# A change to a kernel

A Trainium2 kernel in raw Bass. Each change is traced through the code before it is run; then its result is given, and at the end why.

## The inputs

From the reference program:

~~~python
D_MODEL = 1024
BATCH = 1
SEQ = 512
DEPTH = 1
DEC_BATCH = 1
DEC_SEQ = 64
PAST_LEN = 512
CHUNK = 64
N_META = 16
HEAD_DIM = 64
A_HEADS = 4
B_HEADS = 8
A_WIDTH = A_HEADS * 2 * HEAD_DIM
B_WIDTH = B_HEADS * HEAD_DIM
MIX_WIDTH = A_WIDTH + B_WIDTH
QKV_WIDTH = 3 * MIX_WIDTH
ROT_DIM = HEAD_DIM // 4
ROPE_THETA = 500000.0
Q_BLOCK = 128
N_KEYS = 128
N_EXPERTS = N_KEYS * N_KEYS
PEER_HEADS = 8
PEER_TOPK = 16
D_KEY = 256
TOKEN_BLOCK = 256
EPS = 1e-6
NEG_BIG = -1e30
kernel_name = 'hybrid_diffattn_stickbreak_peer_stream'
_drawn_inputs = setup_inputs
def setup_inputs(seed: int = 0) -> dict:
    key = jax.random.key(seed)
    ks = jax.random.split(key, 19)
    nrm = lambda k, shape, scale=1.0: jax.random.normal(k, shape, jnp.float32) * scale
    t_cache = N_META + PAST_LEN
    return {
        'x_prompt': nrm(ks[0], (BATCH, SEQ, D_MODEL)),
        'x_sample': nrm(ks[1], (DEC_BATCH, DEC_SEQ, D_MODEL)),
        'cache_a_k': nrm(ks[2], (DEPTH, DEC_BATCH, t_cache, A_HEADS, 2 * HEAD_DIM)),
        'cache_a_v': nrm(ks[3], (DEPTH, DEC_BATCH, t_cache, A_HEADS, 2 * HEAD_DIM)),
        'cache_b_k': nrm(ks[4], (DEPTH, DEC_BATCH, t_cache, B_HEADS, HEAD_DIM)),
        'cache_b_v': nrm(ks[5], (DEPTH, DEC_BATCH, t_cache, B_HEADS, HEAD_DIM)),
        'meta_tokens': nrm(ks[6], (N_META, D_MODEL)),
        'g_attn': 1.0 + nrm(ks[7], (DEPTH, D_MODEL), 0.02),
        'w_qkv': nrm(ks[8], (DEPTH, D_MODEL, QKV_WIDTH), D_MODEL ** -0.5),
        'diff_lambda': nrm(ks[9], (DEPTH, 4, HEAD_DIM), 0.1),
        'a_norm_g': 1.0 + nrm(ks[10], (DEPTH, 2 * HEAD_DIM), 0.02),
        'b_norm_g': 1.0 + nrm(ks[11], (DEPTH, HEAD_DIM), 0.02),
        'w_o': nrm(ks[12], (DEPTH, MIX_WIDTH, D_MODEL), MIX_WIDTH ** -0.5),
        'g_ffn': 1.0 + nrm(ks[13], (DEPTH, D_MODEL), 0.02),
        'w_peer_q': nrm(ks[14], (DEPTH, D_MODEL, PEER_HEADS * D_KEY), D_MODEL ** -0.5),
        'peer_sub_keys': nrm(ks[15], (DEPTH, 2, N_KEYS, D_KEY // 2), (D_KEY // 2) ** -0.5),
        'peer_u': nrm(ks[16], (DEPTH, N_EXPERTS, D_MODEL), D_MODEL ** -0.5),
        'peer_v': nrm(ks[17], (DEPTH, N_EXPERTS, D_MODEL), PEER_HEADS ** -0.5),
        'g_final': 1.0 + nrm(ks[18], (D_MODEL,), 0.02),
    }
def setup_inputs(seed=0):
    import zlib
    import numpy as np
    out = dict(_drawn_inputs(seed))
    spreads = {}
    factors = {'diff_lambda': 3.393,
     'a_norm_g': 3.286,
     'b_norm_g': 3.03,
     'g_ffn': 8.462,
     'g_final': 8.307}
    for name, (base, spread) in spreads.items():
        noise = np.random.default_rng([zlib.crc32(name.encode()), seed]).standard_normal(out[name].shape)
        drawn = base * np.exp(spread * noise) if base else spread * noise
        out[name] = __import__('jax').numpy.asarray(drawn.astype(out[name].dtype))
    for name, factor in factors.items():
        out[name] = (out[name] * factor).astype(out[name].dtype)
    return out
~~~

## The kernel

This version passes the check below. Parts that the changes do not touch are left out, as marked.

~~~python
from contextlib import ExitStack
import numpy as np
import concourse.bass as bass
from concourse import mybir
F32 = mybir.dt.float32
F32R = mybir.dt.float32r
U32 = mybir.dt.uint32
ALU = mybir.AluOpType
ACT = mybir.ActivationFunctionType
AX_X = mybir.AxisListType.X
P = 128
D = 1024
KC = D // P
N_META, SEQ, DEC, PAST = 16, 512, 64, 512
HD = 64
AH, BH = 4, 8
KP = N_META + SEQ
T = KP + DEC
TQ = SEQ + DEC
HQ = TQ // 2
HT = T // 2
# ... lines 22 to 24 left out
SCALE = HD ** -0.5
# ... lines 26 to 46 left out
HR = 6
HOT_AHEAD = 4
HEADS, TOPK = 8, 16
PAIRS = HEADS * TOPK
assert U3_TILES == 14 and Q_PER % GR == 0 and BATCH_PER % 2 == 0 and Q_PER % HR == 0 and RT_TILES * RT_TOK == TQ == G_BATCH * G_TOK
C_ID, C_TRI, C_ONE, C_SEL, C_ROT, C_MASK, C_NEG, C_IOTA = (P * n for n in range(8))
# ... lines 53 to 59 stand in the diff
PK = [0, 1, 2, 3, 4]
K_ROWS = [128, 128, 128, 128, 80]
Q_FROM = [0, 112, 240, 368, 496]
P_OFF = [0, 512, 912, 1184, 1584]
# ... lines 64 to 72 left out
NA = 5 * AH
A_SHAPE = [(P, i + 1, 16) for i in range(4)] + [(64, 4, 80)]
GROUPS = [
    [("s", kt, S_OFF[kt] - 1328, 64) for kt in range(4)] + [("p", 4, 256, 16), ("s", 4, 272, 64)],
    [("p", 3, 272, 144), ("p", 2, 0, 272)],
# ... lines 78 to 84 stand in the diff
    with ExitStack() as ctx:
        base = [16512]
        def at(name, shape, dt, off):
            return nc.alloc_sbuf_tensor_at(name, shape, dt, offset=off)
        def fixed(name, shape, dt=F32):
            n = 4 * int(np.prod(shape[1:]))
# ... lines 91 to 93 left out
            return at(name, shape, dt, off)
        def sem(name):
            return ctx.enter_context(nc.semaphore(name))
        xh = fixed("xh", [P, KC, T])
        cst = fixed("cst", [P, C_W])
# ... lines 99 to 109 left out
        region = base[0]
        assert region <= 229344 - 121472
        off = region
# ... lines 113 to 117 left out
        off += 4096
        v_cache = at("v_cache", [P, 4, 1024], F32, off)
        norm_off = off
        off += 4 * 4096
# ... lines 122 to 133 stand in the diff
        log_lo = at("log_lo", [P, 2, B_COLS], F32R, off)
        off += 2 * B_COLS * 4
        t_abs = at("t_abs", [P, 3, 512], F32, off)
# ... lines 137 to 139 left out
        assert off <= region
        prob = at("prob", [P, 3, 512], F32, region + 8 * T * 4)
# ... lines 142 to 146 left out
        off = region
        q_t = at("q_t", [P, 16, TQ], F32, off)
# ... lines 149 to 158 left out
        off += 16 * TQ * 4
# ... lines 160 to 169 left out
        act_st = at("act_st", [P, 2, TQ], F32, off)
        off += 2 * TQ * 4
# ... lines 172 to 176 left out
        rt_t = at("rt_t", [P, 4, TQ], F32, region + 16 * TQ * 4)
        g_hi = at("g_hi", [P, RT_TILES, PAIRS], F32R, region + 16 * TQ * 4 + 9216)
        g_lo = at("g_lo", [P, RT_TILES, PAIRS], F32R, region + 16 * TQ * 4 + 9216 + 3072)
        gexp = at("gexp", [P, RT_TILES, PAIRS], F32, region + 16 * TQ * 4 + 9216 + 6144)
        gsum = at("gsum", [P, 2, RT_TILES * HEADS], F32, region + 16 * TQ * 4 + 9216 + 9216)
        hot_off = region + 16 * TQ * 4 + 9216
# ... lines 183 to 186 left out
        off = region
        m1_hi = at("m1_hi", [P, KC, TQ], F32R, off)
        off += KC * TQ * 4
        m1_lo = at("m1_lo", [P, KC, TQ], F32R, off)
        off += KC * TQ * 4
        g_in = at("g_in", [P, 2, G_BATCH, KC, G_TOK], F32, off)
        off += 2 * KC * TQ * 4
        act_in = at("act_in", [P, 2, 4, TQ], F32, off)
        off += 2 * 4 * TQ * 4
        gated = at("gated", [P, 2, TQ], F32, off)
        off += 2 * TQ * 4
        assert off <= 229344
        y_st = at("y_st", [P, KC, TQ], F32, region)
# ... lines 200 to 211 stand in the diff
        w_split = sem("w_split")
        half_done = sem("half_done")
        free_qkv, free_wo, free_pq = sem("free_qkv"), sem("free_wo"), sem("free_pq")
        free_u, free_v = sem("free_u"), sem("free_v")
        norm_sems = {n: {k: sem(f"{n}_{k}") for k in ("sq", "sum", "std", "rs", "x", "hi", "lo")}
                     for n in ("n1", "nm", "n2", "nf")}
        vt_done, vt_taken = sem("vt_done"), sem("vt_taken")
        q_scaled, cos_done = sem("q_scaled"), sem("cos_done")
        rot_done, rope_step, rope_done = sem("rot_done"), sem("rope_step"), sem("rope_done")
        lam_in_s = sem("lam_in_s")
        prep_done, lam_step, lam_exp = sem("prep_done"), sem("lam_step"), sem("lam_exp")
        ks_ready = sem("ks_ready")
        b_z, b_abs, b_exp, b_ln, b_log = sem("b_z"), sem("b_abs"), sem("b_exp"), sem("b_ln"), sem("b_log")
        b_raw, b_pos, b_hi, b_lo, b_consts = sem("b_raw"), sem("b_pos"), sem("b_hi"), sem("b_lo"), sem("b_consts")
        b_cum, b_prob, b_av, b_out = sem("b_cum"), sem("b_prob"), sem("b_av"), sem("b_out")
        a_s, a_max, a_neg, a_prob = sem("a_s"), sem("a_max"), sem("a_neg"), sem("a_prob")
        a_step, a_w, a_t, a_wt, a_o, a_out = (sem("a_step"), sem("a_w"), sem("a_t"), sem("a_wt"), sem("a_o"),
                                              sem("a_out"))
        kv_stored, ak_stored = sem("kv_stored"), sem("ak_stored")
        subk_in, sc_done, sc_taken = sem("subk_in"), sem("sc_done"), sem("sc_taken")
        cur_ready, top_read, r_step, routed_s = sem("cur_ready"), sem("top_read"), sem("r_step"), sem("routed_s")
        route_held = sem("route_held")
        g_step, g_exped, g_split = sem("g_step"), sem("g_exped"), sem("g_split")
        rt_done, rt_taken = sem("rt_done"), sem("rt_taken")
        act_stored = [sem("act_stored0"), sem("act_stored1")]
        rtb_ready = sem("rtb_ready")
        hot_ready, hot_used, gm_taken = sem("hot_ready"), sem("hot_used"), sem("gm_taken")
        hot_j_ready, hot_held = sem("hot_j_ready"), sem("hot_held")
        g_stored = [sem("g_stored0"), sem("g_stored1")]
        g_in_s = [sem("g_in0"), sem("g_in1")]
        act_in_s = [sem("act_in0"), sem("act_in1")]
        v_prod, v_hi, v_lo = sem("v_prod"), sem("v_hi"), sem("v_lo")
        y_stored = sem("y_stored")
        block = ctx.enter_context(nc.Block())
        MULT, ADD, SUB = ALU.mult, ALU.add, ALU.subtract
# ... lines 247 to 254 left out
        def groups_of(u, half=None):
            return [q for m in range(48) if half is None or m // 24 == half for q in groups_at(u, m)]
        @block.sync
        def _(sp):
# ... lines 259 to 261 left out
            sp.dma_start(cst[:], consts).then_inc(consts_in, 16)
            sp.dma_start(gn[:], gains).then_inc(consts_in, 16)
            for c in range(KC):
                sp.dma_start(xh[:, c], x_t[:, c]).then_inc(x_in[c], 16)
            def load_tile(n, slot):
                sp.wait_ge(w_split, n + 1)
                sp.dma_start(raw[:, slot], w_tiles[bass.ds(n * P, P), :]).then_inc(raw_in[slot], 16)
# ... lines 269 to 332 left out
            for c in range(KC):
                sp.wait_ge(norm_sems["nf"]["x"], c + 1)
# ... lines 335 to 337 left out
        def _(pool):
            pool.dma_start(lam_in[:], lam_p.partition_broadcast(P)).then_inc(lam_in_s, 16)
            pool.dma_start(tab[:], tables).then_inc(tables_in, 16)
            pool.dma_start(k_cache[:, :, 0:KP], cache_k).then_inc(caches_in, 16)
            pool.wait_ge(norm_sems["n1"]["lo"], KC)
            pool.dma_start(v_cache[:], cache_v).then_inc(caches_in, 16)
            pool.wait_ge(free_qkv, 4 + 2 * N_QKV)
            pool.dma_start(vs_t[:, :, 0:N_META], cache_vt).then_inc(caches_in, 16)
# ... lines 346 to 349 left out
            for c in range(8):
                pool.wait_ge(rot_done, c + 1)
                nc.gpsimd.tensor_tensor(qkv[:, c, :], qkv[:, c, :], tab[:, 0, :], MULT).then_inc(cos_done, 1)
# ... lines 353 to 359 stand in the diff
            pool.dma_start(subk[:], sub_keys).then_inc(subk_in, 16)
            pool.wait_ge(rt_taken, RT_TILES)
            pool.sem_inc(hot_j_ready, 18)
            with pool.Fori(0, U2_ITERS) as it:
                for q in range(Q_PER):
# ... lines 365 to 368 left out
                    nc.gpsimd.tensor_tensor(
                        hot_j[:, q % HR], eq_j[:, q % 3].unsqueeze(1).broadcast_to((P, 2, 4, P)),
                        rt_b[:, nb % 2, 2:4, 4 * qq:4 * qq + 4].unsqueeze(3).broadcast_to((P, 2, 4, P)),
                        MULT).then_inc(hot_j_ready, 1)
        @block.tensor
        def _(pe):
            pe.sem_inc(half_done, 4)
            def tile(n, slot, k, free, hi, lo, col, width, after=None, chunk=None):
                pe.wait_ge(w_split, n + 3)
                for h in range(2):
# ... lines 379 to 381 left out
                    for kc in range(KC):
                        if chunk is not None and h == 0:
                            chunk(kc)
                        for w, x in ((w_hi, hi), (w_hi, lo), (w_lo, hi)):
                            mm = nc.tensor.matmul(ps[:, 2 * slot + h, 0:width], w[:, slot, kc, :],
                                                  x[:, kc, c0:c0 + width], start=(m == 0), stop=(m == 23))
                            m += 1
                            if m == 24:
# ... lines 390 to 408 stand in the diff
                    tile(n, u % 2, n, free_qkv, m0_hi, m0_lo, 0, HT, chunk=split_of("n1"))
            pe.wait_ge(free_qkv, 4 + 2 * N_QKV)
            for k in range(8):
# ... lines 412 to 414 left out
                nc.tensor.matmul(ps[:, b, 0:512], rot, qkv[:, k, 0:512], start=True, stop=True)
                nc.tensor.matmul(ps[:, b + 1, 0:T - 512], rot, qkv[:, k, 512:T],
                                 start=True, stop=True).then_inc(rot_done, 1)
                for i in range(12 * k // 8, 12 * (k + 1) // 8):
# ... lines 419 to 424 left out
                    for c in range(4):
# ... lines 426 to 430 left out
                        mm = nc.tensor.transpose(ps[0:rows, i % 4, c * P:(c + 1) * P], src, ident)
                    mm.then_inc(vt_done, 1)
            pe.wait_ge(vt_taken, 12)
            pe.wait_ge(q_scaled, 1)
            def qk(h, kind, kt, dst, start):
# ... lines 436 to 443 left out
                return nc.tensor.matmul(dst, k, q, start=start, stop=True, skip_group_check=True)
            def b_sums(idx):
# ... lines 446 to 448 left out
                def add(lhs, rhs, rows, o, n):
                    return nc.tensor.matmul(ps[0:rows, idx % 6, o:o + n], lhs, rhs, start=False, stop=True,
                                            skip_group_check=True)
                if u == 0:
                    for lg in (log_hi, log_lo):
                        for k2 in range(4, 0, -1):
                            r2 = K_ROWS[k2]
                            rhs = lg[0:r2, hp, S_OFF[k2]:S_OFF[k2] + 64].unsqueeze(1).broadcast_to((r2, k2, 64))
# ... lines 457 to 459 left out
                    mm = add(ident_r[0:80, 0:80], negm_r[0:80, 0:80], 80, 256, 80)
                else:
                    for _, kt, o, n in GROUPS[u]:
# ... lines 463 to 467 left out
                        nm, m0 = (P - 16, 16) if kt == 0 else (P, 0)
                        mm = add(ident_r[:], negm_r[:, m0:m0 + nm], P, o, nm)
                mm.then_inc(b_cum, 1)
            def b_values(idx):
# ... lines 472 to 477 left out
                for kind, kt, o, n in GROUPS[u]:
# ... lines 479 to 485 left out
                    mm = nc.tensor.matmul(dst, v, prob[0:rows, idx % 3, o:o + n], start=start, stop=True,
                                          skip_group_check=True)
                mm.then_inc(b_av, 1)
            pe.wait_ge(b_consts, 1)
            for s in range(4 * BH + B_LAG + 2):
                if s < 4 * BH:
# ... lines 492 to 495 left out
                    for k, (kind, kt, o, n) in enumerate(GROUPS[s % 4]):
                        mm = qk(s // 4, kind, kt, ps[0:K_ROWS[kt], s % 6, o:o + n], k == 0)
                    mm.then_inc(b_z, 1)
# ... lines 499 to 502 left out
            pe.wait_ge(b_out, BH)
            pe.wait_ge(ks_ready, 1)
            def a_scores(idx):
                h, i = idx // 5, idx % 5
                for m in range(2):
# ... lines 508 to 515 left out
                    for b0 in range(0, w, 512):
                        n = min(512, w - b0)
                        mm = nc.tensor.matmul(ps[0:rows, 2 * m + b0 // 512, 0:n], q, keys[:, b0:b0 + n],
                                              start=True, stop=True)
                    mm.then_inc(a_s, 1)
            def a_transpose(idx):
# ... lines 522 to 526 left out
                for kt in range(full):
                    nc.tensor.transpose(ps[:, 4, kt * rows:(kt + 1) * rows], w_a[0:rows, idx % 2, kt * P:(kt + 1) * P],
                                        ident[0:rows, 0:rows])
                nc.tensor.transpose(ps[0:part, 5, 0:rows], w_a[0:rows, idx % 2, full * P:full * P + part],
                                    ident[0:rows, 0:rows]).then_inc(a_t, 1)
            def a_values(idx):
# ... lines 533 to 537 left out
                for kt in range(full + 1):
# ... lines 539 to 544 left out
                    mm = nc.tensor.matmul(ps[:, 6 + idx % 2, 0:rows], v, wt, start=(kt == 0), stop=(kt == full))
                mm.then_inc(a_o, 1)
            a_scores(0)
            for idx in range(NA + 1):
                if idx + 1 < NA:
                    a_scores(idx + 1)
                if idx >= 1:
                    a_values(idx - 1)
# ... lines 553 to 568 stand in the diff
                pe.wait_ge(norm_sems["nm"]["lo"], kc + 1)
            for c in range(3):
                nm_factors(c)
# ... lines 572 to 580 stand in the diff
                         chunk=split_of("n2"))
            pe.wait_ge(free_pq, 4 + 2 * N_PQ)
            pe.wait_ge(subk_in, 16)
            for i in range(RT_TILES * 4):
# ... lines 585 to 587 left out
                for j in range(4):
                    hp = 4 * b + j
                    mm = nc.tensor.matmul(ps[0:RT_TOK, 4 + i % 4, j * P:(j + 1) * P],
                                          q_t[:, hp, t * RT_TOK:(t + 1) * RT_TOK], subk[:, hp % 2, :],
                                          start=True, stop=True)
                mm.then_inc(sc_done, 1)
            with pe.Fori(0, RT_TILES) as it:
                for u in range(U1_PER):
                    n = it * U1_PER + u
                    tile(n + B_U, u % 2, n, free_u, m0_hi, m0_lo, 0, HQ)
            for u in range(MID_TILES):
                n = U1_TILES + u
                tile(n + B_U, u % 2, n, free_u, m0_hi, m0_lo, 0, HQ)
            pe.wait_ge(g_split, 2)
            for t in range(RT_TILES):
                if t >= 2:
                    pe.wait_ge(rt_taken, t - 1)
                for k, src in enumerate((routed[0:RT_TOK, t, 0, :], routed[0:RT_TOK, t, 1, :],
                                         g_hi[0:RT_TOK, t, :].bitcast(F32), g_lo[0:RT_TOK, t, :].bitcast(F32))):
                    mm = nc.tensor.transpose(ps[:, 4 + t % 2, k * RT_TOK:(k + 1) * RT_TOK], src,
                                             ident[0:RT_TOK, 0:RT_TOK])
                mm.then_inc(rt_done, 1)
            pe.sem_inc(hot_used, HR)
            with pe.Fori(0, U2_ITERS) as it:
                def scatter(q):
# ... lines 613 to 616 left out
                    for t in range(4):
                        dst = ps[:, 4 + q % GR, t * P:(t + 1) * P]
                        nc.tensor.matmul(dst, hot_i[:, q % HR, t, :], hot_j[:, q % HR, 0, t, :],
                                         start=True, stop=False)
                        mm = nc.tensor.matmul(dst, hot_i[:, q % HR, t, :], hot_j[:, q % HR, 1, t, :],
                                              start=False, stop=True)
                    mm.then_inc(hot_used, 1)
                for u in range(U2_PER):
                    n = it * U2_PER + (B_U2 + u)
                    tile(n + B_U, u % 2, n, free_u, m0_hi, m0_lo, 0, HQ,
                         lambda m: [scatter(q) for q in groups_at(u, m)])
            with pe.Fori(0, U3_TILES // 2) as it:
                for u in range(2):
                    n = it * 2 + (B_U3 + u)
                    tile(n + B_U, u, n, free_u, m0_hi, m0_lo, 0, HQ)
            pe.wait_ge(free_u, 4 + 2 * N_EXP_J)
            def v_group(g, gg, last):
                hi, lo = ((m1_hi, m1_lo), (m0_hi, m0_lo))[gg]
                pe.wait_ge(v_lo, g * 8 + 24)
# ... lines 636 to 649 stand in the diff
                act.wait_ge(raw_in[slot], k * 16)
                act.wait_ge(half_done, n * 2 + 2)
                nc.scalar.copy(w_hi[:, slot], raw[:, slot]).then_inc(hi_ready, 1)
            def squares(name, c, src, w):
# ... lines 654 to 664 stand in the diff
                    nc.scalar.copy(m0_hi[:, c, 0:w], ntmp[:, c % 2, 0:w]).then_inc(norm_sems[name]["hi"], 1)
            act.wait_ge(consts_in, 32)
            nc.scalar.copy(ones_r[:], ones)
            nc.scalar.copy(tri_r[:], tri)
            nc.scalar.copy(ident_r[:], ident)
            nc.scalar.copy(negm_r[:], negm).then_inc(b_consts, 1)
            act.wait_ge(lam_step, 2)
            nc.scalar.activation(lam[:, 2:4], lam[:, 0:2], ACT.Exp).then_inc(lam_exp, 1)
            for c in range(KC):
# ... lines 674 to 680 stand in the diff
                    hi_part(it * 4 + (u + 1), (u + 1) % 2, it * 2 + ((u + 1) // 2 + 1))
                    for h in range(2):
                        act.wait_ge(half_done, it * 8 + (2 * u + h + 5))
                        nc.scalar.copy(qkv[:, bass.ds(it * 4 + u, 1), h * HT:(h + 1) * HT],
                                       ps[:, 2 * (u % 2) + h:2 * (u % 2) + h + 1, 0:HT]).then_inc(free_qkv, 1)
# ... lines 686 to 689 left out
            for i in range(12):
# ... lines 691 to 694 left out
                nc.scalar.copy(dst, ps[0:rows, i % 4, :]).then_inc(vt_taken, 1)
            nc.scalar.preload_act_table_set("natural_log_exp_and_others")
            act.wait_ge(kv_stored, 48)
            for s in range(4 * BH + B_LAG + 3):
                done = s - B_LAG - 1
                if done >= 5 and done % 4 == 1:
# ... lines 701 to 703 left out
                    nc.scalar.copy(qkv[r:r + 64, c, N_META:KP], ps[r:r + 64, 6, :])
                    nc.scalar.copy(qkv[r:r + 64, c, KP:T], ps[r:r + 64, 7, 0:64]).then_inc(b_out, 1)
                if 0 <= done < 4 * BH:
# ... lines 707 to 709 left out
                    for rows, o, n in UNITS[done % 4][1]:
                        e = nc.scalar.activation(prob[0:rows, done % 3, o:o + n], ps[0:rows, done % 6, o:o + n],
                                                 ACT.Exp)
                    e.then_inc(b_prob, 1)
                if s < 4 * BH:
# ... lines 715 to 720 left out
                    for rows, o, n in UNITS[s % 4][1]:
                        t = t_abs[0:rows, s % 3, o:o + n]
                        e = nc.scalar.activation(t, t, ACT.Ln, bias=1.0)
                    e.then_inc(b_ln, 1)
                if 1 <= s <= 4 * BH:
# ... lines 726 to 729 left out
                    for rows, o, n in UNITS[u][1]:
                        off = UNITS[u][0] + o
                        e = nc.scalar.copy(log_hi[0:rows, h % 2, off:off + n], t_abs[0:rows, (s - 1) % 3, o:o + n])
                    e.then_inc(b_hi, 1)
            for s in range(NA + 2):
                if s < NA:
                    i = s % 5
                    rows, w = (P, 144 + P * i) if i < 4 else (64, T)
                    for m in range(2):
# ... lines 739 to 741 left out
                        nc.scalar.activation(p_a[0:rows, 2 * (s % 2) + m, 0:w], psf[0:rows, 1024 * m:1024 * m + w],
                                             ACT.Exp, bias=stat[0:rows, 2 + m:3 + m], scale=SCALE,
                                             accum_out=stat[0:rows, 4 + m:5 + m]).then_inc(a_prob, 1)
                if s >= 2:
# ... lines 746 to 749 left out
                    nc.scalar.copy(qkv[:, 8 + h, q0:q0 + rows], ps[:, 6 + s % 2, 0:rows]).then_inc(a_out, 1)
                if 1 <= s <= NA:
# ... lines 752 to 755 left out
                    nc.scalar.copy(wt_a[:, (s - 1) % 2, 0:full, 0:rows],
                                   ps[:, 4, 0:full * rows].rearrange("p (k q) -> p k q", q=rows))
                    nc.scalar.copy(wt_a[0:part, (s - 1) % 2, full, 0:rows], ps[0:part, 5, 0:rows]).then_inc(a_wt, 1)
# ... lines 759 to 765 stand in the diff
            for u in range(N_WO):
                hi_part(B_WO + u + 1, (u + 1) % 2, (B_WO + u + 1) // 2 + 1)
                if u >= 1:
                    act.wait_ge(free_wo, 4 + 2 * u)
# ... lines 770 to 776 stand in the diff
                for u in range(4):
                    n0 = B_PQ + u
                    hi_part(it * 4 + (n0 + 1), (u + 1) % 2, it * 2 + ((n0 + 1) // 2 + 1))
                    for h in range(2):
                        act.wait_ge(half_done, it * 8 + (2 * n0 + h + 5))
                        nc.scalar.copy(q_t[:, bass.ds(it * 4 + u, 1), h * HQ:(h + 1) * HQ],
                                       ps[:, 2 * (u % 2) + h:2 * (u % 2) + h + 1, 0:HQ]).then_inc(free_pq, 1)
            for i in range(RT_TILES * 4):
                t, b = i // 4, i % 4
                act.wait_ge(sc_done, i + 1)
                nc.scalar.copy(score[0:RT_TOK, t, 4 * b:4 * b + 4, :],
                               ps[0:RT_TOK, 4 + i % 4, :].rearrange("p (j n) -> p j n", j=4)).then_inc(sc_taken, 1)
            act.wait_ge(sc_taken, RT_TILES * 4)
            def v_high(g8, j, buf):
                act.wait_ge(v_prod, g8 + (j + 1))
                nc.scalar.copy((m1_hi, m0_hi)[buf][:, j, 0:TQ], gated[:, j % 2, :]).then_inc(v_hi, 1)
            def u_step(n, n0, u, it, per, between=None):
                hi_part(n + (B_U + 1), (u + 1) % 2, it * (per // 2) + ((B_U + n0 + 1) // 2 + 1))
                act.wait_ge(act_stored[u % 2], it * (8 * per) + (16 * (n0 // 2) + 16))
                for h in range(2):
                    if between is not None:
                        between(h)
                    act.wait_ge(half_done, n * 2 + (2 * B_U + h + 5))
                    nc.scalar.activation(act_st[:, u % 2, h * HQ:(h + 1) * HQ], ps[:, 2 * (u % 2) + h, 0:HQ],
                                         ACT.Gelu).then_inc(free_u, 1)
            with act.Fori(0, RT_TILES) as it:
                act.wait_ge(top_read, it + 1)
                nc.scalar.copy(cur[0:RT_TOK].unsqueeze(1),
# ... lines 805 to 813 left out
            for t in range(RT_TILES):
                act.wait_ge(rt_done, t + 1)
                nc.scalar.copy(rt_t[:, :, t * RT_TOK:(t + 1) * RT_TOK],
                               ps[:, 4 + t % 2, 0:4 * RT_TOK].rearrange("p (k t) -> p k t", k=4)).then_inc(rt_taken, 1)
            act.wait_ge(rt_taken, RT_TILES)
            act.sem_inc(gm_taken, GR)
            def rows_of(b, slot):
                act.wait_ge(hot_ready, b * 9 + 9)
                act.wait_ge(hot_j_ready, b * 9 + 9)
                nc.scalar.copy(rt_b[:, slot], rt_t[:, :, bass.ds(b * G_TOK, G_TOK)]).then_inc(rtb_ready, 1)
            def u2_iteration(it, last):
                def take_gates(q):
# ... lines 826 to 831 left out
                    nc.scalar.copy(g_st[:, nb % 2, :, 4 * qq:4 * qq + 4],
                                   ps[:, 4 + q % GR, :].rearrange("p (t j) -> p j t", t=4)).then_inc(gm_taken, 1)
# ... lines 834 to 845 left out
            def v_steps(g, gg, last):
                for c in range(KC):
# ... lines 848 to 852 left out
                    elif c >= 1:
                        act.wait_ge(free_v, 4 + 2 * ((N_GROUP - 1) * KC + c))
                        residual_squares("nf", c - 1)
            with act.Fori(0, N_GROUP // 2 - 1) as it:
                for gg in range(2):
                    v_steps(it * 2 + gg, gg, False)
            v_steps(N_GROUP - 2, 0, False)
# ... lines 860 to 876 stand in the diff
                    dve.wait_ge(s["hi"], c + 1)
                    TT(m0_lo[:, c, 0:w], ntmp[:, c % 2, 0:w], m0_hi[:, c, 0:w].bitcast(F32), SUB).then_inc(s["lo"], 1)
# ... lines 879 to 885 stand in the diff
                low(KC - 1)
            dve.wait_ge(consts_in, 32)
            dve.wait_ge(lam_in_s, 16)
            lp = lam_in[:].rearrange("p (a b d) -> p a b d", a=2, b=2)
            TT(lp[:, :, 0, :], lp[:, :, 0, :], lp[:, :, 1, :], MULT).then_inc(lam_step, 1)
# ... lines 891 to 896 left out
            TS(gn[:, G_A:G_A + 1], gn[:, G_A:G_A + 1], 1.0 - LAM_INIT, None, MULT).then_inc(lam_step, 1)
# ... lines 898 to 901 left out
            factors("n1", T)
            normed("n1", lambda c: xh[:, c, :], lambda c: gn[:, G_ATTN + c:G_ATTN + c + 1], T)
# ... lines 904 to 908 left out
            for c in range(9):
                if c < 8:
# ... lines 911 to 914 left out
                    TT(rtmp[:, c % 2, :], psf[:, 512 * b:512 * b + T], tab[:, 1, :], MULT).then_inc(rope_step, 1)
# ... lines 916 to 919 left out
            def b_first(idx):
# ... lines 921 to 924 left out
                for rows, o, n in UNITS[u][1]:
                    last = TS(t_pos[0:rows, idx % 2, o:o + n], ps[0:rows, idx % 6, o:o + n], 0.0, None, ALU.max)
# ... lines 927 to 930 left out
                for rows, o, n in UNITS[u][1]:
                    last = nc.vector.scalar_tensor_tensor(t_abs[0:rows, idx % 3, o:o + n],
                                                          t_pos[0:rows, idx % 2, o:o + n], -2.0,
                                                          ps[0:rows, idx % 6, o:o + n], MULT, ADD)
# ... lines 935 to 958 left out
            for idx in range(4 * BH):
                if idx + 1 < 4 * BH:
# ... lines 961 to 964 left out
            b_third(4 * BH - 1)
            k_step = 0
            dve.wait_ge(b_out, BH)
# ... lines 968 to 972 left out
            def a_greatest(idx):
                i = idx % 5
                rows, w = (P, 144 + P * i) if i < 4 else (64, T)
                for m in range(2):
                    dve.wait_ge(a_s, 2 * idx + m + 1)
                    if i < 4:
                        e0 = 1024 * m + w
                        if w > 512 and w - CHUNK < 512:
                            nc.vector.memset(psf[0:CHUNK, e0 - CHUNK:1024 * m + 512], NEG)
                            a_step_done(nc.vector.memset(psf[0:CHUNK, 1024 * m + 512:e0], NEG))
                        else:
                            a_step_done(nc.vector.memset(psf[0:CHUNK, e0 - CHUNK:e0], NEG))
                    nc.vector.tensor_reduce(stat[0:rows, m:m + 1], psf[0:rows, 1024 * m:1024 * m + w], AX_X,
                                            ALU.max).then_inc(a_max, 1)
                    dve.wait_ge(a_max, 2 * idx + m + 1)
                    TS(stat[0:rows, 2 + m:3 + m], stat[0:rows, m:m + 1], -SCALE, None, MULT).then_inc(a_neg, 1)
            a_greatest(0)
            for idx in range(NA):
# ... lines 991 to 994 left out
                a_step_done(nc.vector.reciprocal(stat[0:rows, 6:8], stat[0:rows, 4:6]))
                TT(stat[0:rows, 8:9], stat[0:rows, 7:8], lam[0:rows, 5:6], MULT).then_inc(a_step, 1)
# ... lines 997 to 999 left out
                a_step_done(TS(w_a[0:rows, idx % 2, 0:w], p_a[0:rows, p0, 0:w], stat[0:rows, 6:7], None, MULT))
                nc.vector.scalar_tensor_tensor(w_a[0:rows, idx % 2, 0:w], p_a[0:rows, p0 + 1, 0:w], stat[0:rows, 8:9],
                                               w_a[0:rows, idx % 2, 0:w], MULT, ADD).then_inc(a_w, 1)
                if idx + 1 < NA:
# ... lines 1004 to 1013 stand in the diff
                lo_part(B_WO + u + 1, (u + 1) % 2)
                for h in range(2):
                    dve.wait_ge(half_done, 2 * (B_WO + u) + h + 5)
                    dst = xh[:, u, N_META + h * HQ:N_META + (h + 1) * HQ]
                    TT(dst, ps[:, 2 * (u % 2) + h, 0:HQ], dst, ADD).then_inc(free_wo, 1)
            factors("n2", TQ)
            normed("n2", lambda c: xh[:, c, N_META:T], lambda c: gn[:, G_FFN + c:G_FFN + c + 1], TQ)
# ... lines 1021 to 1027 left out
            def route(it):
# ... lines 1029 to 1062 left out
                link(TT(cand[0:R], s4[:, :, 0, :].unsqueeze(3).broadcast_to((R, HEADS, TOPK, TOPK)),
                        s4[:, :, 1, :].unsqueeze(2).broadcast_to((R, HEADS, TOPK, TOPK)), ADD))
# ... lines 1065 to 1137 left out
            def one_hot(it, q):
# ... lines 1139 to 1143 left out
                def rows(k):
                    return rt_b[:, nb % 2, k, 4 * qq:4 * qq + 4].unsqueeze(2).broadcast_to((P, 4, P))
                TT(eq_j[:, q % 3], iota.unsqueeze(1).broadcast_to((P, 4, P)), rows(1), ALU.is_equal)
                TT(hot_i[:, q % HR], iota.unsqueeze(1).broadcast_to((P, 4, P)), rows(0),
# ... lines 1148 to 1160 left out
            def product(g8, gg, j, kg, ka):
# ... lines 1162 to 1165 left out
                TT(gated[:, j % 2, :].rearrange("p (b t) -> p b t", b=G_BATCH),
                   act_in[:, j // 4, j % 4, :].rearrange("p (b t) -> p b t", b=G_BATCH),
                   g_in[:, gg, :, j, :], MULT).then_inc(v_prod, 1)
                dve.wait_ge(v_hi, g8 + (j + 1))
                TT((m1_lo, m0_lo)[gg][:, j, 0:TQ], gated[:, j % 2, :],
                   (m1_hi, m0_hi)[gg][:, j, 0:TQ].bitcast(F32), SUB).then_inc(v_lo, 1)
# ... lines 1172 to 1178 left out
            def v_steps(g, gg, it, last):
                for c in range(KC):
# ... lines 1181 to 1187 left out
                    for h in range(2):
                        dve.wait_ge(half_done, g * (2 * KC) + (2 * (B_V + c) + h + 5))
                        dst = xh[:, c, N_META + h * HQ:N_META + (h + 1) * HQ]
                        TT(dst, ps[:, 2 * (c % 2) + h, 0:HQ], dst, ADD).then_inc(free_v, 1)
            with dve.Fori(0, N_GROUP // 2 - 1) as it:
                for gg in range(2):
                    v_steps(it * 2 + gg, gg, it, False)
            v_steps(N_GROUP - 2, 0, N_GROUP // 2 - 1, False)
            v_steps(N_GROUP - 1, 1, N_GROUP // 2 - 1, True)
# ... lines 1197 to 1203 stand in the diff
    k, m = np.arange(P)[:, None], np.arange(P)[None, :]
    c = np.zeros((P, C_W), np.float32)
# ... lines 1206 to 1217 stand in the diff
        if d[j] % HD < half:
            c[j + half, C_ROT + j] = -1
        elif d[j] % HD < 2 * half:
            c[j - half, C_ROT + j] = 1
    c[:, C_MASK:C_MASK + P] = k < m
    c[:, C_NEG:C_NEG + P] = np.where(k < m, 0, NEG)
    c[:, C_IOTA:C_IOTA + P] = m
    c[:, C_IOTA16:C_IOTA16 + TOPK] = np.arange(TOPK)
    c[:, C_EPS] = EPS
    inv = (np.float32(500000.0) ** (-np.arange(half, dtype=np.float32) * np.float32(2.0) / np.float32(2 * half)))
    ang = np.arange(T, dtype=np.float32)[None, :] * inv.astype(np.float32)[:, None]
    tab = np.zeros((P, 2, T), np.float32)
    tab[:, 0] = 1
    for j in range(P):
# ... lines 1232 to 1243 stand in the diff
    gains = np.concatenate([col(g_attn[0]), col(g_ffn[0]), col(g_final), col(a_norm_g[0]),
                            np.concatenate([b_norm_g[0], b_norm_g[0]]).reshape(P, 1)], axis=1)
    def k_t(c):
        return np.asarray(c).reshape(KP, 4, P).transpose(2, 1, 0)
    cache_k = np.concatenate([k_t(cache_a_k[0, 0]), k_t(cache_b_k[0, 0])], axis=1)
    va, vb = np.asarray(cache_a_v)[0, 0].reshape(KP, 512), np.asarray(cache_b_v)[0, 0].reshape(KP, 512)
    v = np.concatenate([va, vb], axis=1)
    cache_v = v[:512].reshape(4, P, 1024).transpose(1, 0, 2)
    cache_vt = v[512:].T.reshape(8, P, N_META).transpose(1, 0, 2)
    def w_t(w):
        w = np.asarray(w)
        return w.reshape(KC, P, w.shape[1] // P, P).transpose(2, 1, 0, 3).reshape(-1, KC * P)
    u_t = np.asarray(peer_u)[0].reshape(P, P, KC, P).transpose(1, 3, 2, 0).reshape(-1, KC * P)
    v_t = np.asarray(peer_v)[0].reshape(P, N_GROUP, 8, KC, P).transpose(1, 3, 0, 2, 4).reshape(-1, KC * P)
    w_tiles = np.concatenate([w_t(w_qkv[0]), w_t(w_o[0]), w_t(w_peer_q[0]), u_t, v_t], axis=0)
# ... lines 1259 to 1265 stand in the diff
        args.append(nc.dram_tensor(name, a.shape, F32, kind="ExternalInput").ap())
    args.append(nc.dram_tensor("y_t", (KC, P, TQ), F32, kind="ExternalOutput").ap())
    args.append(nc.dram_tensor("kv_t", (4, P, 4, T), F32, kind="ExternalOutput").ap())
    bass_hybrid_step(nc, *args)
    out = run_bass_kernel_spmd(nc, [arrays], core_ids=[0]).results[0]
    y = out["y_t"].reshape(D, TQ).T
    a_k, a_v, b_k, b_v = out["kv_t"].transpose(0, 3, 2, 1).reshape(4, T, 512)
    a_shape, b_shape = (1, 1, -1, AH, 2 * HD), (1, 1, -1, BH, HD)
    parts = [(a_k, a_shape), (a_v, a_shape), (b_k, b_shape), (b_v, b_shape)]
    return ((np.ascontiguousarray(y[None, :SEQ]), np.ascontiguousarray(y[None, SEQ:]))
            + tuple(np.ascontiguousarray(a[:KP].reshape(s)) for a, s in parts)
            + tuple(np.ascontiguousarray(a[KP:].reshape(s)) for a, s in parts))
~~~

## The check

Each version is built for the chip and then run in the instruction-level simulator with its race detector on. The run must end, and the outputs must be finite and agree with the reference within bounds. A version can fail by a data race, a semaphore race, a deadlock, NaN or inf, wrong values, a read of memory that it has not written, or a refusal by the build. The simulator fills memory that was never written with NaN and refuses most reads of bytes that still belong to an earlier tile.

## Change 1, to the kernel above

~~~diff
--- before.py
+++ after.py
@@ -53,7 +53,7 @@
 C_IOTA16 = 8 * P
 C_EPS = C_IOTA16 + TOPK
 C_W = C_EPS + 1
-NH_ROWS = 12
+N_HEADS = AH + BH
 NM_BANK = (4, 6, 2)
 G_ATTN, G_FFN, G_FINAL, G_A, G_B = 0, 8, 16, 24, 25
 G_W = 26
@@ -78,7 +78,7 @@
     [("p", 1, 0, 400)],
     [("p", 0, 0, 512)],
 ]
-def bass_hybrid_step(nc, x_t, consts, tables, spread, gains, lam_p, cache_k, cache_v, cache_vt, w_tiles, sub_keys,
+def bass_hybrid_step(nc, x_t, consts, tables, gains, lam_p, cache_k, cache_v, cache_vt, w_tiles, sub_keys,
                      y_out, kv_out):
     g_dram = nc.dram_tensor("gates_scattered", (G_BATCH * P, P * G_TOK), F32).ap()
     act_dram = nc.dram_tensor("activated", (N_EXP_J * P, TQ), F32).ap()
@@ -122,12 +122,12 @@
         k_cache = at("k_cache", [P, 8, T], F32, off)
         off += 8 * T * 4
         tab = at("tab", [P, 2, T], F32, off)
-        spr = at("spr", [P, KC, P], F32, off)
         off += 2 * T * 4
         assert off <= 229344
         nsq = at("nsq", [P, 2, T], F32, norm_off)
         nrs = at("nrs", [P, T], F32, norm_off + 2 * T * 4)
         ntmp = at("ntmp", [P, 2, T], F32, norm_off + 4 * T * 4)
+        head_f = at("head_f", [P, 5, BH * HD], F32, region)
         off = m0_off
         log_hi = at("log_hi", [P, 2, B_COLS], F32R, off)
         off += 2 * B_COLS * 4
@@ -200,12 +200,13 @@
         ps = ctx.enter_context(nc.psum_tensor("ps", [P, 8, 512], F32))
         psf = ps[:].rearrange("p b n -> p (b n)")
         ident, tri = cst[:, C_ID:C_ID + P], cst[:, C_TRI:C_TRI + P]
-        ones, sel = cst[:, C_ONE:C_ONE + P], cst[:, C_SEL:C_SEL + NH_ROWS * KC]
+        ones, sel = cst[:, C_ONE:C_ONE + P], cst[:, C_SEL:C_SEL + N_HEADS * KC]
         rot, mask = cst[:, C_ROT:C_ROT + P], cst[:, C_MASK:C_MASK + P]
         negm, iota = cst[:, C_NEG:C_NEG + P], cst[:, C_IOTA:C_IOTA + P]
         iota16, eps = cst[:, C_IOTA16:C_IOTA16 + TOPK], cst[:, C_EPS:C_EPS + 1]
         consts_in, x_in = sem("consts_in"), [sem(f"x_in{c}") for c in range(KC)]
-        spread_in, nm_factored = sem("spread_in"), sem("nm_factored")
+        head_f_ready = sem("head_f_ready")
+        factored = {n: sem(f"{n}_factored") for n in ("n1", "nm", "n2", "nf")}
         tables_in, caches_in = sem("tables_in"), sem("caches_in")
         raw_in = [sem("raw_in0"), sem("raw_in1")]
         hi_ready = sem("hi_ready")
@@ -353,7 +354,6 @@
             pool.wait_ge(rope_done, 8)
             nc.gpsimd.tensor_copy(k_cache[:, 0:4, KP:T], qkv[:, 4:8, KP:T]).then_inc(ks_ready, 1)
             pool.dma_start(kv_out[0], qkv[:, 4:8, :]).then_inc(ak_stored, 16)
-            pool.dma_start(spr[0:NH_ROWS], spread).then_inc(spread_in, 16)
             pool.wait_ge(kv_stored, 48)
             pool.wait_ge(ak_stored, 16)
             pool.wait_ge(a_out, 5 * AH)
@@ -390,19 +390,29 @@
                                 mm.then_inc(half_done, 1)
                             if after is not None:
                                 after(24 * h + m - 1)
-            def norm_sum(name, c, halves, weights=ones, rows=P):
-                s = norm_sems[name]
-                pe.wait_ge(s["sq"], c + 1)
-                for h in range(2):
-                    mm = nc.tensor.matmul(ps[0:rows, 4 + h, 0:halves], weights,
-                                          nsq[:, c % 2, h * halves:(h + 1) * halves], start=(c == 0),
-                                          stop=(c == KC - 1), skip_group_check=True)
-                mm.then_inc(s["sum"], 1)
+            def norm_sum(name, c, w, weights=ones[:, 0:1]):
+                pe.wait_ge(norm_sems[name]["sq"], c + 1)
+                r = weights.shape[1]
+                for b in range(5):
+                    m = min(P, w - P * b)
+                    mm = nc.tensor.matmul(ps[0:m, 4, r * b:r * b + r], nsq[:, c % 2, P * b:P * b + m], weights,
+                                          start=(c == 0 and b == 0), stop=(c == KC - 1), skip_group_check=True)
+                mm.then_inc(norm_sems[name]["sum"], 1)
+            def spread(name, bank, w, r, factor):
+                for b in range(5):
+                    m = min(P, w - P * b)
+                    o = 512 * bank + P * b
+                    mm = nc.tensor.matmul(psf[:, o:o + m], factor(b, m), ident[0:m, 0:m], start=True, stop=True)
+                mm.then_inc(factored[name], 1)
+            def spread_all(name, w):
+                pe.wait_ge(norm_sems[name]["rs"], 2)
+                spread(name, 6, w, 1, lambda b, m: nrs[0:m, b:b + 1].broadcast_to((m, P)))
             def split_of(name):
                 return lambda kc: pe.wait_ge(norm_sems[name]["lo"], kc + 1)
             pe.wait_ge(consts_in, 32)
             for c in range(KC):
-                norm_sum("n1", c, HT)
+                norm_sum("n1", c, T)
+            spread_all("n1", T)
             with pe.Fori(0, N_QKV // 4) as it:
                 for u in range(4):
                     n = it * 4 + u
@@ -553,16 +563,18 @@
                 if idx < NA:
                     a_transpose(idx)
             for c in range(KC):
-                norm_sum("nm", c, HQ, sel[:, NH_ROWS * c:NH_ROWS * (c + 1)], NH_ROWS)
-            pe.wait_ge(spread_in, 16)
-            pe.wait_ge(norm_sems["nm"]["rs"], 1)
+                norm_sum("nm", c, TQ, sel[:, N_HEADS * c:N_HEADS * (c + 1)])
+            pe.wait_ge(norm_sems["nm"]["rs"], 2)
             def nm_factors(c):
                 if c >= 3:
                     pe.wait_ge(norm_sems["nm"]["x"], c - 2)
-                for h in range(2):
-                    mm = nc.tensor.matmul(ps[:, NM_BANK[c % 3] + h, 0:HQ], spr[0:NH_ROWS, c, :],
-                                          nrs[0:NH_ROWS, h * HQ:(h + 1) * HQ], start=True, stop=True)
-                mm.then_inc(nm_factored, 1)
+                if c == 4:
+                    pe.wait_ge(head_f_ready, 1)
+                def factor(b, m):
+                    if c < 4:
+                        return nrs[0:m, N_HEADS * b + c:N_HEADS * b + c + 1].broadcast_to((m, P))
+                    return head_f[0:m, b, P * (c - 4):P * (c - 3)]
+                spread("nm", NM_BANK[c % 3], TQ, N_HEADS, factor)
             def merged_chunk(kc):
                 if kc < KC - 3:
                     nm_factors(kc + 3)
@@ -572,9 +584,10 @@
             for u in range(N_WO):
                 tile(B_WO + u, u % 2, u, free_wo, m0_hi, m0_lo, 0, HQ, chunk=merged_chunk if u == 0 else None)
                 if u >= 2:
-                    norm_sum("n2", u - 2, HQ)
+                    norm_sum("n2", u - 2, TQ)
             for c in range(KC - 2, KC):
-                norm_sum("n2", c, HQ)
+                norm_sum("n2", c, TQ)
+            spread_all("n2", TQ)
             with pe.Fori(0, N_PQ // 4) as it:
                 for u in range(4):
                     tile(it * 4 + (B_PQ + u), u % 2, it * 4 + u, free_pq, m0_hi, m0_lo, 0, HQ,
@@ -636,14 +649,15 @@
                 for c in range(KC):
                     tile(g * KC + (B_V + c), c % 2, g * KC + c, free_v, hi, lo, 0, HQ)
                     if last and c >= 2:
-                        norm_sum("nf", c - 2, HQ)
+                        norm_sum("nf", c - 2, TQ)
             with pe.Fori(0, N_GROUP // 2 - 1) as it:
                 for gg in range(2):
                     v_group(it * 2 + gg, gg, False)
             v_group(N_GROUP - 2, 0, False)
             v_group(N_GROUP - 1, 1, True)
             for c in range(KC - 2, KC):
-                norm_sum("nf", c, HQ)
+                norm_sum("nf", c, TQ)
+            spread_all("nf", TQ)
         @block.scalar
         def _(act):
             def hi_part(n, slot, k):
@@ -654,11 +668,11 @@
                 if c >= 2:
                     act.wait_ge(norm_sems[name]["sum"], c - 1)
                 nc.scalar.square(nsq[:, c % 2, 0:w], src).then_inc(norm_sems[name]["sq"], 1)
-            def deviations(name, halves, scale, rows=P):
+            def deviations(name, w, scale, r=1):
                 act.wait_ge(norm_sems[name]["sum"], KC)
-                for h in range(2):
-                    nc.scalar.activation(nrs[0:rows, h * halves:(h + 1) * halves], ps[0:rows, 4 + h, 0:halves],
-                                         ACT.Sqrt, bias=eps[0:rows], scale=scale).then_inc(norm_sems[name]["std"], 1)
+                for m, o, n in ((P, 0, 4 * r), (w - 4 * P, 4 * r, r)):
+                    nc.scalar.activation(nrs[0:m, o:o + n], ps[0:m, 4, o:o + n], ACT.Sqrt, bias=eps[0:m],
+                                         scale=scale).then_inc(norm_sems[name]["std"], 1)
             def highs(name, w):
                 for c in range(KC):
                     act.wait_ge(norm_sems[name]["x"], c + 1)
@@ -674,7 +688,7 @@
                 act.wait_ge(x_in[c], 16)
                 squares("n1", c, xh[:, c, :], T)
             hi_part(0, 0, 1)
-            deviations("n1", HT, 1.0 / D)
+            deviations("n1", T, 1.0 / D)
             highs("n1", T)
             with act.Fori(0, N_QKV // 4) as it:
                 for u in range(4):
@@ -759,7 +773,13 @@
             act.wait_ge(a_out, 5 * AH)
             for c in range(KC):
                 squares("nm", c, merged(c), TQ)
-            deviations("nm", HQ, 1.0, NH_ROWS)
+            deviations("nm", TQ, 1.0, N_HEADS)
+            act.wait_ge(norm_sems["nm"]["rs"], 2)
+            by_head = nrs[:, 0:5 * N_HEADS].rearrange("p (b h) -> p b h", b=5)[:, :, AH:N_HEADS]
+            wide = head_f[:].rearrange("p b (h d) -> p b h d", h=BH)
+            nc.scalar.copy(wide[:, 0:4], by_head[:, 0:4].unsqueeze(3).broadcast_to((P, 4, BH, HD)))
+            m = TQ - 4 * P
+            nc.scalar.copy(wide[0:m, 4], by_head[0:m, 4].unsqueeze(2).broadcast_to((m, BH, HD))).then_inc(head_f_ready, 1)
             highs("nm", TQ)
             def residual_squares(name, c):
                 squares(name, c, xh[:, c, N_META:T], TQ)
@@ -770,7 +790,7 @@
                     residual_squares("n2", u - 1)
             act.wait_ge(free_wo, 4 + 2 * N_WO)
             residual_squares("n2", KC - 1)
-            deviations("n2", HQ, 1.0 / D)
+            deviations("n2", TQ, 1.0 / D)
             highs("n2", TQ)
             act.wait_ge(ak_stored, 16)
             with act.Fori(0, N_PQ // 4) as it:
@@ -860,17 +880,20 @@
             v_steps(N_GROUP - 1, 1, True)
             act.wait_ge(free_v, 4 + 2 * N_GROUP * KC)
             residual_squares("nf", KC - 1)
-            deviations("nf", HQ, 1.0 / D)
+            deviations("nf", TQ, 1.0 / D)
         @block.vector
         def _(dve):
             TT, TS = nc.vector.tensor_tensor, nc.vector.tensor_scalar
             def lo_part(n, slot):
                 dve.wait_ge(hi_ready, n + 1)
                 TT(w_lo[:, slot], raw[:, slot], w_hi[:, slot].bitcast(F32), SUB).then_inc(w_split, 1)
-            def factors(name, w, rows=P):
+            def factors(name, w, r=1):
                 dve.wait_ge(norm_sems[name]["std"], 2)
-                nc.vector.reciprocal(nrs[0:rows, 0:w], nrs[0:rows, 0:w]).then_inc(norm_sems[name]["rs"], 1)
-                dve.wait_ge(norm_sems[name]["rs"], 1)
+                for m, o, n in ((P, 0, 4 * r), (w - 4 * P, 4 * r, r)):
+                    nc.vector.reciprocal(nrs[0:m, o:o + n], nrs[0:m, o:o + n]).then_inc(norm_sems[name]["rs"], 1)
+            def spread_factors(name, w):
+                dve.wait_ge(factored[name], 1)
+                return psf[:, 512 * 6:512 * 6 + w]
             def normed(name, src, gain, w, factor=None):
                 s = norm_sems[name]
                 def low(c):
@@ -879,7 +902,7 @@
                 for c in range(KC):
                     if c >= 2:
                         dve.wait_ge(s["lo"], c - 1)
-                    f = nrs[:, 0:w] if factor is None else factor(c)
+                    f = spread_factors(name, w) if factor is None else factor(c)
                     nc.vector.scalar_tensor_tensor(ntmp[:, c % 2, 0:w], src(c), gain(c), f, MULT, MULT).then_inc(s["x"], 1)
                     if c >= 1:
                         low(c - 1)
@@ -1004,10 +1027,10 @@
                     a_greatest(idx + 1)
             dve.wait_ge(a_t, 5 * AH)
             dve.wait_ge(a_o, 5 * AH)
-            factors("nm", TQ, NH_ROWS)
+            factors("nm", TQ, N_HEADS)
             def head_factors(c):
-                dve.wait_ge(nm_factored, c + 1)
-                return ps[:, NM_BANK[c % 3]:NM_BANK[c % 3] + 2, 0:HQ]
+                dve.wait_ge(factored["nm"], c + 1)
+                return psf[:, 512 * NM_BANK[c % 3]:512 * NM_BANK[c % 3] + TQ]
             normed("nm", lambda c: merged(c), lambda c: gn[:, G_A:G_A + 1] if c < 4 else gn[:, G_B:G_B + 1], TQ,
                    head_factors)
             for u in range(N_WO):
@@ -1197,7 +1220,7 @@
             factors("nf", TQ)
             for c in range(KC):
                 nc.vector.scalar_tensor_tensor(y_st[:, c], xh[:, c, N_META:T], gn[:, G_FINAL + c:G_FINAL + c + 1],
-                                               nrs[:, 0:TQ], MULT, MULT).then_inc(norm_sems["nf"]["x"], 1)
+                                               spread_factors("nf", TQ), MULT, MULT).then_inc(norm_sems["nf"]["x"], 1)
 R_LINKS = 17
 R_STEPS = 22
 def constants():
@@ -1206,12 +1229,10 @@
     c[:, C_ID:C_ID + P] = k == m
     c[:, C_TRI:C_TRI + P] = k >= m
     c[:, C_ONE:C_ONE + P] = 1
-    spread = np.zeros((NH_ROWS, KC, P), np.float32)
     for j in range(KC):
         for d in range(P):
-            row = j if j < 4 else 4 + 2 * (j - 4) + d // HD
-            c[d, C_SEL + NH_ROWS * j + row] = 1.0 / (P if j < 4 else HD)
-            spread[row, j, d] = 1
+            head = j if j < 4 else 4 + 2 * (j - 4) + d // HD
+            c[d, C_SEL + N_HEADS * j + head] = 1.0 / (P if j < 4 else HD)
     half = HD // 8
     d = np.arange(P)
     for j in range(P):
@@ -1232,12 +1253,12 @@
         if d[j] % HD < 2 * half:
             tab[j, 0] = np.cos(ang[d[j] % half])
             tab[j, 1] = np.sin(ang[d[j] % half])
-    return c, tab, spread
+    return c, tab
 def kernel(x_prompt, x_sample, cache_a_k, cache_a_v, cache_b_k, cache_b_v, meta_tokens, g_attn, w_qkv,
            diff_lambda, a_norm_g, b_norm_g, w_o, g_ffn, w_peer_q, peer_sub_keys, peer_u, peer_v, g_final):
     import concourse.bacc as bacc
     from concourse.bass_utils import run_bass_kernel_spmd
-    consts, tab, spread = constants()
+    consts, tab = constants()
     x = np.concatenate([meta_tokens, x_prompt[0], x_sample[0]], axis=0)
     x_t = x.T.reshape(KC, P, T).transpose(1, 0, 2)
     col = lambda g: np.asarray(g).reshape(-1, P).T
@@ -1259,7 +1280,7 @@
     sub_keys = np.asarray(peer_sub_keys)[0].transpose(2, 0, 1)
     nc = bacc.Bacc("TRN2", target_bir_lowering=False, num_devices=1)
     arrays, args = {}, []
-    for name, a in (("x_t", x_t), ("consts", consts), ("tables", tab), ("spread", spread), ("gains", gains),
+    for name, a in (("x_t", x_t), ("consts", consts), ("tables", tab), ("gains", gains),
                     ("lam_p", np.asarray(diff_lambda)[0].reshape(256)), ("cache_k", cache_k), ("cache_v", cache_v),
                     ("cache_vt", cache_vt), ("w_tiles", w_tiles), ("sub_keys", sub_keys)):
         arrays[name] = np.ascontiguousarray(a)
~~~

### Trace

1. Diff inventory.
- Constants: NH_ROWS becomes N_HEADS = 12. The `spread` input, `spr`, `spread_in` and `nm_factored` go.
- `head_f` [P,5,512] F32 is placed at `region`. Semaphores `head_f_ready` and four `factored` are added.
- Pool: the `spr` load goes.
- PE: `norm_sum` swaps operands and writes bank 4 columns r*b. `spread`/`spread_all` write banks 6,7 (and `NM_BANK` for nm). `nm_factors` is rewritten.
- ACT: `deviations` handles two blocks; after nm's, ACT fills `head_f`.
- DVE: `factors` does two reciprocals; `normed` and the final scaling read factors from PSUM.
- Host: `constants` returns two values and the argument lists shrink.

2. Transposed sums. With T=592, blocks are 128 four times, then 80; with TQ=576 the last is 64. Output `ps[0:m, 4, r*b:r*b+r]` is nsq.T times the weights (a column of ones for r=1, 12 columns of `sel` for nm), so token P*b+i lands in row i, columns r*b to r*b+r-1. Columns reach 5 for r=1 and 60 for r=12. Only c=0,b=0 has start, with m=128, so it clears bank 4 in all four quadrants. Blocks b=1..4 at c=0 then find clear bits and overwrite; c=1..7 add. The Trainium skill's PSUM page requires disjoint columns for this idiom, and they are disjoint. Rows 80..95 of block 4 get their bit set without data, but nobody reads them.

3. Deviations and reciprocals. Blocks are (128, 0, 4r) and (w-512, 4r, r). For r=12 that is columns 0..47, and 48..59 on 64 rows. `std` reaches 2, DVE waits 2, then `rs` reaches 2. PE and ACT both wait for 2. The dropped `rs` wait in DVE is not needed for `normed`, since DVE now reads PSUM after `factored`.

4. Spread. lhsT is `nrs[0:m,b:b+1].broadcast_to((m,P))` and rhs is `ident[0:m,0:m]`, giving out[p,j] = nrs[j,b]. K matches at m, M is 128. Offsets at bank 6 are 3072, 3200, 3328, 3456, then 3584, which is bank 7 column 0. No matmul crosses a bank. Four start=True groups share bank 6, each closed at once with nothing accumulating later, so bit clearing loses nothing. The DVE reads 592 contiguous columns over two banks, as the rope line also reads; it has one PSUM tensor input, the other being SBUF, which is legal.

5. Could banks be reused too early? nm c=0..2 use banks 4,6,2. Bank 4 was read by `deviations` before rs=2. c=3 reuses bank 4 after x>=1; c=5 reuses 2,3 after x>=3; c=7 reuses 6,7 after x>=5. Tile 0 uses banks 0,1; tile 1 uses 2,3 only after tile 0 waited lo=8. norm_sum n2 begins after u=2, beyond x=8. n2's spread into 6,7 also follows that. Score matmuls in banks 4..7 come after tiles that waited n2's lo=8. For nf, bank 6 was last emptied by gate copies on ACT; v_hi/v_lo put PE behind ACT. These all close.

6. Is there a deadlock? PE runs factors 0..2, then at kc=0 c=3 needs x>=1, which DVE gives from factored=1. At kc=1, c=4 needs `head_f_ready`; ACT writes it after rs=2 and before `highs`, depending on nothing from PE beyond sums. kc=0 waits lo=1: x1, then ACT hi 1, after the `head_f` copies, then low(0), which DVE issues after x2; factored=2 exists. Progress continues to kc=7.

7. Values for heads. `sel` column 12c+head carries 1/128 or 1/64; block b column 12b+head. c<4 uses head c. For c>=4, `head_f[., b, 128(c-4):128(c-3)]` covers B heads 2(c-4) and 2(c-4)+1, 64 wide each, matching d//HD. The copies fill rows 0..127 for b<4 and rows 0..63 for b=4, all that is read. The operand [P,4,8,64] with last step 0 has three free dims.

8. Is `nrs` overwritten early? n2's deviations wait sum=8 from PE, which issued after the nm spread matmuls, and matmuls complete in order. ACT's own `head_f` read of nrs is also past by then. Closed.

9. What did `head_f` land on? It covers region+0 .. region+10240. The `qkv` allocation line is among those left out. Printed sizes after `off = region` are 4096 + 16384 + 16384 + 18944 + 4736 = 60544. Adding 24 chunks of 2368 (56832) makes 117376, and 4096 more gives exactly the 121472 in the assert. `prob` at region + 8*T*4 fits skipping chunks 0..7 (A queries and keys, still needed in the B phase) and landing on stored chunks 8 and up. So qkv starts at `region`, by this evidence.

10. Overlap by chunk. Chunks 0..3 occupy 0..9471: the A queries. Chunk 4 starts at 9472. `head_f` block 4 spans 8192..10239, so its elements 320..511 lie on chunk 4 columns 0..191, partitions 0..63. The second ACT copy writes these.

11. Who else touches chunk 4? PE's score reads are over: ACT waited `a_out` 20, which follows a_o. But `pool.dma_start(kv_out[0], qkv[:, 4:8, :]).then_inc(ak_stored, 16)` reads it by DMA. The data is known read only when ak_stored is 16. ACT's wait for it, `act.wait_ge(ak_stored, 16)`, stands after `highs("n2", TQ)`, right before q_t is written at `region`; the `head_f` copies come well earlier.

12. Is there an indirect order? Pool itself waits ak_stored 16, then a_out, then issues subk and increments `subk_in`, which PE waits for only after the PQ tiles. `ks_ready` is incremented before the store is issued. `kv_stored` 48 counts other stores. The chain to the copy (a_out, sum, std, rs) passes through PE, ACT and DVE, none with a printed wait on ak_stored. The SP lines left out might hold one; nothing printed shows that. The DMA page says only the full semaphore orders a DMA with what follows. Elapsed attention time does not order it. So the store's read and ACT's write of chunk 4 are unordered.

13. Remaining places. Removing the `spr` load drops its wait too; `tab` is not rewritten. Host argument order matches the signature: x_t, consts, tables, gains. y_st uses `region` long after `head_f` is read.

14. Weighing. Arithmetic, banks and waits among PE, ACT and DVE hold. The fault is the 768 bytes by which `head_f` runs into A-key chunk 4 while its output DMA is not waited for. It rests on qkv being at `region`, which the size sum and `prob` support. The expected result is a data race report between the kv_out[0] DMA and the ACT copy into `head_f`.

Verdict before the run: it fails with a data race (chance of passing: 17 in 100).

### Result

The version failed with a data race.

~~~text
RaceCondition: Single-core race (core 0)
WRITE(head_f_73) without proper synchronization with prior op READ(qkv_64) that updates ak_stored to 16, but this WRITE only waited on ak_stored >= 0. The prior op is SDMA packets on SWDGE queue 0 (qPoolDynamic) engines 0,1,2,3,4,5,6,7,8,9,10,11,12,13,14,15 (#5 on engine 0).
Prior Instruction I-1010 :  PL DMACopy out=[dt.float32@kv_t_set:[[2368, 128], [1, 2368]]] in=[dt.float32@qkv_64_set+2368:[[14208, 128], [1, 2368]]] queue=qPoolDynamic mode=Copy oob_is_err=True cce_op=AluOpType.bypass single_packet=False ant_dge_precooked=False  update:S[ak_stored]+=16
Current Instruction I-8447 : ACT TensorCopy out=[dt.float32@head_f_73_set+2048:[[2560, 64], [1, 512]]] in=[dt.float32@nrs_71_set+52:[[592, 64], [1, 8], [0, 64]]]  update:S[head_f_ready]++1
~~~

## Trying a fix

Steps 10 to 12 found this: I-1010, the `kv_out[0]` store, reads `qkv` chunks 4 to 7 (offset 2368), and I-8447, the second `head_f` copy (offset 2048, 64 partitions), writes with `ak_stored >= 0`. That copy needs the count of 16; the first copy stays below chunk 4.

~~~diff
--- before.py
+++ after.py
@@ -780,4 +780,5 @@
             nc.scalar.copy(wide[:, 0:4], by_head[:, 0:4].unsqueeze(3).broadcast_to((P, 4, BH, HD)))
             m = TQ - 4 * P
+            act.wait_ge(ak_stored, 16)
             nc.scalar.copy(wide[0:m, 4], by_head[0:m, 4].unsqueeze(2).broadcast_to((m, BH, HD))).then_inc(head_f_ready, 1)
             highs("nm", TQ)
~~~

The full count of 16 means that the store has landed, so its reads precede the write. Pool issues that store after `ks_ready` and waits for nothing from this ACT section, so no cycle of waits arises; the later wait for 16 stays true. No space or count changes. The remaining risk is a fault in the later n2 or nf norms that this report hid; the traced waits and banks there make it small. Chance of passing: 88 in 100.

The patched version passed the check.

The pass confirms that the one added wait orders the store's reads before the block 4 write, and that no later fault was hidden; the patched version was not run on a chip. It cures the fault. That the first copy stays below chunk 4 rests on a left-out line, the allocation of `qkv`. The patch gives up only the overlap of the store with the block 4 copy and with what ACT does after that copy, and leaves the later wait on `ak_stored` redundant.

## Why change 1 failed

The deciding rule is in the Trainium skill's DMA page: once the full completion count has arrived a DMA has finished with its bytes, and no smaller count says so. Before the change no `head_f` existed, and ACT's printed wait on `ak_stored` stood before `q_t`, the first printed write that needed it.

A chip has the same unordered pair. Attention probably gives the store ample time, but a late one would send head factors out as A keys. Not run.

The trace in hindsight. The forecast of the trace was right, and by the real cause; steps 10 to 12 decided it. Step 9's size sum is false: it counts 16384 twice. `v_cache` and `norm_off` are followed by one `off += 4 * 4096`, since `norm_off` takes the offset reached before it and `v_cache` the same one, so the printed sizes add to 4096 + 16384 + 18944 + 4736 = 44160. With the 24 chunks that makes 100992, which is 20480 short of the 121472 in the assert, not 4096. The verdict does not depend on that sum.

Step 9 rested on a left-out allocation: that `qkv` starts at `region` was inferred from the sum, which in truth leaves 20480 bytes unseen and so shows little, and from `prob`. The reported conflict supports it. Step 12 left open a hidden wait in the SP lines; the message settles that nothing ordered the copy after the store, directly or indirectly. Step 5's bank claims and step 6's progress are consistent with the patched version passing.

To carry over. When a change places a new buffer over an old one, compare byte ranges chunk by chunk and check that the first write to the shared bytes is ordered, by its own engine's wait or through another engine's, after the full count of every outgoing DMA that may still be reading them; a wait placed for a later reuse of the region does not cover an earlier one.
